# Reworked overflow-expert passes and y-row stores in the hierarchical MoE: unrolled extra passes, earlier gathers, stores issued from the scalar queue

A Trainium2 kernel in raw Bass, reviewed for correctness before it was run.

## The reference

~~~python
import math
import jax, jax.numpy as jnp
from jax import lax
import numpy as np
D_MODEL = 1024
BATCH = 1
SEQ = 512
DEPTH = 2
DEC_BATCH = 8
DEC_SEQ = 4
PAST_LEN = 1024
PAGE_SIZE = 128
N_ATTN_LAYERS = (DEPTH + 1) // 2
N_CONV_LAYERS = DEPTH // 2
A_WIDTH = D_MODEL // 2
HD_A = 64
H_A = A_WIDTH // (2 * HD_A)
DK_A = 2 * HD_A
DV_A = 2 * HD_A
B_WIDTH = D_MODEL - A_WIDTH
CONV_B_WIDTH = 31
C_WIDTH = D_MODEL
CONV_C_WIDTH = 3
IN_EVEN = 3 * A_WIDTH + 2 * B_WIDTH
N_GROUPS = 4
EXPERTS_PER_GROUP = 8
N_EXPERTS = N_GROUPS * EXPERTS_PER_GROUP
TOP_K_IN_GROUP = 2
F_EXPERT = 512
MOE_BLOCK = 128
Q_BLOCK = 128
ALIBI_MAX = 8.0
EPS = 1e-6
NEG_BIG = -1e30
kernel_name = 'hybrid_diffattn_conformer_shortconv_hmoe_step'
def rmsnorm(x, g):
    x32 = x.astype(jnp.float32)
    y = x32 * lax.rsqrt(jnp.mean(x32 * x32, axis=-1, keepdims=True) + EPS)
    return (y * g.astype(jnp.float32)).astype(x.dtype)
def layernorm(x, g, b):
    x32 = x.astype(jnp.float32)
    mu = jnp.mean(x32, axis=-1, keepdims=True)
    xc = x32 - mu
    y = xc * lax.rsqrt(jnp.mean(xc * xc, axis=-1, keepdims=True) + EPS)
    return (y * g.astype(jnp.float32) + b.astype(jnp.float32)).astype(x.dtype)
def causal_dwconv(u, buf, w):
    xp = jnp.concatenate([buf.astype(u.dtype), u], axis=1)
    y = lax.conv_general_dilated(xp, w.astype(u.dtype), window_strides=(1,), padding='VALID',
                                 dimension_numbers=('NWC', 'WIO', 'NWC'), feature_group_count=u.shape[-1])
    new_buf = xp[:, xp.shape[1] - (w.shape[0] - 1):]
    return y, new_buf
def ada_mod(c, w, b):
    return jnp.split(jax.nn.silu(c) @ w + b, 6, axis=-1)
def modulate(x, g, shift, scale):
    return rmsnorm(x, g) * (1 + scale[:, None, :]) + shift[:, None, :]
def diff_attn_core(q, k, v, q_pos, k_pos, lam):
    slopes = jnp.exp2(-ALIBI_MAX * jnp.arange(1, H_A + 1, dtype=jnp.float32) / H_A)
    dist = (q_pos[:, None] - k_pos[None, :]).astype(jnp.float32)
    bias = -slopes[:, None, None] * jnp.abs(dist)
    causal = dist >= 0
    scale = HD_A ** -0.5
    def attn_map(qa, ka):
        s = jnp.einsum('bqhd,bkhd->bhqk', qa, ka).astype(jnp.float32) * scale + bias
        return jax.nn.softmax(jnp.where(causal, s, NEG_BIG), axis=-1)
    p = attn_map(q[..., :HD_A], k[..., :HD_A]) - lam * attn_map(q[..., HD_A:], k[..., HD_A:])
    return jnp.einsum('bhqk,bkhd->bqhd', p.astype(v.dtype), v)
def even_mixer(h, k_past, v_past, conv_buf, w_in, q_gain, k_gain, lam_q1, lam_k1, lam_q2, lam_k2,
               lam_init, sub_gain, cb_w, cb_b, cb_ln_g, cb_ln_b, w_out):
    bn, t, _ = h.shape
    proj = h @ w_in
    q, k, v, ga, gb = jnp.split(proj, [A_WIDTH, 2 * A_WIDTH, 3 * A_WIDTH, 3 * A_WIDTH + B_WIDTH], axis=-1)
    q = rmsnorm(q.reshape(bn, t, H_A, 2, HD_A), q_gain).reshape(bn, t, H_A, DK_A)
    k = rmsnorm(k.reshape(bn, t, H_A, 2, HD_A), k_gain).reshape(bn, t, H_A, DK_A)
    v = v.reshape(bn, t, H_A, DV_A)
    lam = (jnp.exp(jnp.sum((lam_q1 * lam_k1).astype(jnp.float32)))
           - jnp.exp(jnp.sum((lam_q2 * lam_k2).astype(jnp.float32))) + lam_init)
    if k_past is None:
        pos = jnp.arange(t, dtype=jnp.int32)
        nb = t // Q_BLOCK
        qb = jnp.moveaxis(q.reshape(bn, nb, Q_BLOCK, H_A, DK_A), 1, 0)
        pb = pos.reshape(nb, Q_BLOCK)
        ob = lax.map(lambda a: diff_attn_core(a[0], k, v, a[1], pos, lam), (qb, pb))
        o = jnp.moveaxis(ob, 0, 1).reshape(bn, t, H_A, DV_A)
    else:
        past = k_past.shape[1]
        k_all = jnp.concatenate([k_past.astype(k.dtype), k], axis=1)
        v_all = jnp.concatenate([v_past.astype(v.dtype), v], axis=1)
        k_pos = jnp.arange(past + t, dtype=jnp.int32)
        q_pos = past + jnp.arange(t, dtype=jnp.int32)
        o = diff_attn_core(q, k_all, v_all, q_pos, k_pos, lam)
    o = (rmsnorm(o, sub_gain) * (1.0 - lam_init)).reshape(bn, t, A_WIDTH)
    u = ga * jax.nn.sigmoid(gb)
    cv, new_buf = causal_dwconv(u, conv_buf, cb_w)
    cv = jax.nn.silu(layernorm(cv + cb_b, cb_ln_g, cb_ln_b))
    out = jnp.concatenate([o, cv], axis=-1) @ w_out
    return out, k, v, new_buf
def odd_mixer(h, conv_buf, w_in, conv_w, w_out):
    bg, cg, hx = jnp.split(h @ w_in, 3, axis=-1)
    y, new_buf = causal_dwconv(cg * hx, conv_buf, conv_w)
    return (bg * y) @ w_out, new_buf
def hier_moe(x, w_group, b_group, w_router, b_router, w_gate_up, w_down):
    bn, t, d = x.shape
    xf = x.reshape(-1, d)
    n = xf.shape[0]
    g_logits = (xf @ w_group).astype(jnp.float32) + b_group
    g_idx = jnp.argmax(g_logits, axis=-1)
    g_w = jnp.take_along_axis(jax.nn.softmax(g_logits, axis=-1), g_idx[:, None], axis=-1)
    e_logits = ((xf @ w_router).astype(jnp.float32) + b_router).reshape(n, N_GROUPS, EXPERTS_PER_GROUP)
    e_in_group = jnp.take_along_axis(e_logits, g_idx[:, None, None], axis=1)[:, 0]
    top_v, top_i = lax.top_k(e_in_group, TOP_K_IN_GROUP)
    weights = g_w * jax.nn.softmax(top_v, axis=-1)
    expert = (g_idx[:, None] * EXPERTS_PER_GROUP + top_i).reshape(-1).astype(jnp.int32)
    nk = n * TOP_K_IN_GROUP
    order = jnp.argsort(expert)
    e_sorted = expert[order]
    tok_sorted = order // TOP_K_IN_GROUP
    w_sorted = weights.reshape(-1)[order]
    sizes = jnp.bincount(expert, length=N_EXPERTS).astype(jnp.int32)
    padded = ((sizes + MOE_BLOCK - 1) // MOE_BLOCK) * MOE_BLOCK
    pad_end = jnp.cumsum(padded)
    pad_start = pad_end - padded
    start = jnp.cumsum(sizes) - sizes
    dest = pad_start[e_sorted] + jnp.arange(nk, dtype=jnp.int32) - start[e_sorted]
    n_blocks = (nk + MOE_BLOCK - 1) // MOE_BLOCK + N_EXPERTS
    xp = jnp.zeros((n_blocks * MOE_BLOCK, d), x.dtype).at[dest].set(xf[tok_sorted])
    block_e = jnp.minimum(jnp.searchsorted(pad_end, jnp.arange(n_blocks, dtype=jnp.int32) * MOE_BLOCK, side='right'),
                          N_EXPERTS - 1)
    def expert_block(a):
        xb, e = a
        gate, up = jnp.split(xb @ w_gate_up[e], 2, axis=-1)
        return (jax.nn.silu(gate) * up) @ w_down[e]
    yp = lax.map(expert_block, (xp.reshape(n_blocks, MOE_BLOCK, d), block_e)).reshape(-1, d)
    y = jax.ops.segment_sum(yp[dest] * w_sorted[:, None].astype(x.dtype), tok_sorted, num_segments=n)
    return y.reshape(bn, t, d)
def setup_inputs(seed: int = 0) -> dict:
    key = jax.random.key(seed)
    ks = iter(jax.random.split(key, 40))
    f32 = jnp.float32
    def nrm(shape, scale):
        return jax.random.normal(next(ks), shape, f32) * scale
    def gain(shape):
        return 1.0 + nrm(shape, 0.05)
    n_pages = PAST_LEN // PAGE_SIZE
    n_pool = (DEC_BATCH * n_pages * 5) // 4
    d = D_MODEL
    inp = {}
    inp['x_prompt'] = nrm((BATCH, SEQ, d), 1.0)
    inp['x_sample'] = nrm((DEC_BATCH, DEC_SEQ, d), 1.0)
    inp['cache_k'] = nrm((N_ATTN_LAYERS, n_pool, PAGE_SIZE, H_A, DK_A), 1.0)
    inp['cache_v'] = nrm((N_ATTN_LAYERS, n_pool, PAGE_SIZE, H_A, DV_A), 1.0)
    inp['state_conv_b'] = nrm((N_ATTN_LAYERS, DEC_BATCH, CONV_B_WIDTH - 1, B_WIDTH), 0.5)
    inp['state_conv_c'] = nrm((N_CONV_LAYERS, DEC_BATCH, CONV_C_WIDTH - 1, C_WIDTH), 0.5)
    inp['page_table'] = jax.random.permutation(next(ks), n_pool)[: DEC_BATCH * n_pages].reshape(
        DEC_BATCH, n_pages).astype(jnp.int32)
    inp['c_prompt'] = nrm((BATCH, d), 1.0)
    inp['c_sample'] = nrm((DEC_BATCH, d), 1.0)
    inp['norm_mix_g'] = gain((DEPTH, d))
    inp['norm_ffn_g'] = gain((DEPTH, d))
    inp['w_ada'] = nrm((DEPTH, d, 6 * d), 0.02)
    inp['b_ada'] = nrm((DEPTH, 6 * d), 0.01)
    inp['w_in_a'] = nrm((N_ATTN_LAYERS, d, IN_EVEN), d ** -0.5)
    inp['q_norm_g'] = gain((N_ATTN_LAYERS, 2, HD_A))
    inp['k_norm_g'] = gain((N_ATTN_LAYERS, 2, HD_A))
    inp['lam_q1'] = nrm((N_ATTN_LAYERS, HD_A), 0.1)
    inp['lam_k1'] = nrm((N_ATTN_LAYERS, HD_A), 0.1)
    inp['lam_q2'] = nrm((N_ATTN_LAYERS, HD_A), 0.1)
    inp['lam_k2'] = nrm((N_ATTN_LAYERS, HD_A), 0.1)
    inp['subln_g'] = gain((N_ATTN_LAYERS, DV_A))
    inp['convb_w'] = nrm((N_ATTN_LAYERS, CONV_B_WIDTH, 1, B_WIDTH), CONV_B_WIDTH ** -0.5)
    inp['convb_b'] = nrm((N_ATTN_LAYERS, B_WIDTH), 0.01)
    inp['convb_ln_g'] = gain((N_ATTN_LAYERS, B_WIDTH))
    inp['convb_ln_b'] = nrm((N_ATTN_LAYERS, B_WIDTH), 0.01)
    inp['w_out_a'] = nrm((N_ATTN_LAYERS, A_WIDTH + B_WIDTH, d), (A_WIDTH + B_WIDTH) ** -0.5)
    inp['w_in_c'] = nrm((N_CONV_LAYERS, d, 3 * C_WIDTH), d ** -0.5)
    inp['convc_w'] = nrm((N_CONV_LAYERS, CONV_C_WIDTH, 1, C_WIDTH), CONV_C_WIDTH ** -0.5)
    inp['w_out_c'] = nrm((N_CONV_LAYERS, C_WIDTH, d), C_WIDTH ** -0.5)
    inp['w_group'] = nrm((DEPTH, d, N_GROUPS), d ** -0.5)
    inp['b_group'] = nrm((DEPTH, N_GROUPS), 0.01)
    inp['w_router'] = nrm((DEPTH, d, N_EXPERTS), d ** -0.5)
    inp['b_router'] = nrm((DEPTH, N_EXPERTS), 0.01)
    inp['w_gate_up'] = nrm((DEPTH, N_EXPERTS, d, 2 * F_EXPERT), d ** -0.5)
    inp['w_down'] = nrm((DEPTH, N_EXPERTS, F_EXPERT, d), F_EXPERT ** -0.5)
    return inp
def reference(x_prompt, x_sample, cache_k, cache_v, state_conv_b, state_conv_c, page_table, c_prompt, c_sample,
              norm_mix_g, norm_ffn_g, w_ada, b_ada, w_in_a, q_norm_g, k_norm_g, lam_q1, lam_k1, lam_q2, lam_k2,
              subln_g, convb_w, convb_b, convb_ln_g, convb_ln_b, w_out_a, w_in_c, convc_w, w_out_c,
              w_group, b_group, w_router, b_router, w_gate_up, w_down):
    xp, xs = x_prompt, x_sample
    bp, bs = xp.shape[0], xs.shape[0]
    k_p, v_p, k_s, v_s, cb_p, cb_s, cc_p, cc_s = [], [], [], [], [], [], [], []
    for l in range(DEPTH):
        sh1p, sc1p, g1p, sh2p, sc2p, g2p = ada_mod(c_prompt, w_ada[l], b_ada[l])
        sh1s, sc1s, g1s, sh2s, sc2s, g2s = ada_mod(c_sample, w_ada[l], b_ada[l])
        hp = modulate(xp, norm_mix_g[l], sh1p, sc1p)
        hs = modulate(xs, norm_mix_g[l], sh1s, sc1s)
        i = l // 2
        if l % 2 == 0:
            lam_init = 0.8 - 0.6 * math.exp(-0.3 * l)
            prm = (w_in_a[i], q_norm_g[i], k_norm_g[i], lam_q1[i], lam_k1[i], lam_q2[i], lam_k2[i], lam_init,
                   subln_g[i], convb_w[i], convb_b[i], convb_ln_g[i], convb_ln_b[i], w_out_a[i])
            zero_buf = jnp.zeros((bp, CONV_B_WIDTH - 1, B_WIDTH), xp.dtype)
            op, kp_new, vp_new, bufp = even_mixer(hp, None, None, zero_buf, *prm)
            k_past = cache_k[i][page_table].reshape(bs, -1, H_A, DK_A)
            v_past = cache_v[i][page_table].reshape(bs, -1, H_A, DV_A)
            os_, ks_new, vs_new, bufs = even_mixer(hs, k_past, v_past, state_conv_b[i], *prm)
            k_p.append(kp_new)
            v_p.append(vp_new)
            k_s.append(ks_new)
            v_s.append(vs_new)
            cb_p.append(bufp)
            cb_s.append(bufs)
        else:
            zero_buf = jnp.zeros((bp, CONV_C_WIDTH - 1, C_WIDTH), xp.dtype)
            op, bufp = odd_mixer(hp, zero_buf, w_in_c[i], convc_w[i], w_out_c[i])
            os_, bufs = odd_mixer(hs, state_conv_c[i], w_in_c[i], convc_w[i], w_out_c[i])
            cc_p.append(bufp)
            cc_s.append(bufs)
        xp = xp + g1p[:, None, :] * op
        xs = xs + g1s[:, None, :] * os_
        hp = modulate(xp, norm_ffn_g[l], sh2p, sc2p)
        hs = modulate(xs, norm_ffn_g[l], sh2s, sc2s)
        moe_prm = (w_group[l], b_group[l], w_router[l], b_router[l], w_gate_up[l], w_down[l])
        xp = xp + g2p[:, None, :] * hier_moe(hp, *moe_prm)
        xs = xs + g2s[:, None, :] * hier_moe(hs, *moe_prm)
    return (xp, xs, jnp.stack(k_p), jnp.stack(v_p), jnp.stack(k_s), jnp.stack(v_s),
            jnp.stack(cb_p), jnp.stack(cb_s), jnp.stack(cc_p), jnp.stack(cc_s))
_drawn_inputs = setup_inputs
def setup_inputs(seed=0):
    import zlib
    import numpy as np
    out = dict(_drawn_inputs(seed))
    spreads = {}
    factors = {'q_norm_g': 3.147,
     'subln_g': 2.814,
     'convb_b': 8.0,
     'convb_ln_b': 25.515,
     'b_group': 24.671,
     'b_router': 14.873,
     'convb_ln_g': 3.912}
    for name, (base, spread) in spreads.items():
        noise = np.random.default_rng([zlib.crc32(name.encode()), seed]).standard_normal(out[name].shape)
        drawn = base * np.exp(spread * noise) if base else spread * noise
        out[name] = __import__('jax').numpy.asarray(drawn.astype(out[name].dtype))
    for name, factor in factors.items():
        out[name] = (out[name] * factor).astype(out[name].dtype)
    return out
~~~

## The kernel before

This version passed the check below.

Parts that the change does not touch are left out, as marked.

~~~python
from contextlib import ExitStack
import numpy as np
import concourse.bass as bass
from concourse import mybir
F32 = mybir.dt.float32
I32 = mybir.dt.int32
ALU = mybir.AluOpType
ACT = mybir.ActivationFunctionType
AX = mybir.AxisListType.X
P = 128
D = 1024
KD = D // P
TP, NSEQ, TS = 512, 8, 4
NS = NSEQ * TS
T = TP + NS
NT = TP // P + 1
LS = NT - 1
H, HD = 4, 64
PAST, PAGE = 1024, 128
NPG = PAST // PAGE
BW = 31
PAD = BW - 1
E, G, EG = 32, 4, 8
FE = 512
CAP = 64
NB = -(-T // CAP)
PAIRS = E // 2
XTRA = 2 * (2 * T // CAP)
XR = -(-(E + XTRA + NB - 1) * CAP // P) * P
BIG = 1e30
EPS = 1e-6
LAM_INIT = 0.2
NR = E + G
MODS = 6
SLOT = 4096
NSLOT = 6
C_ID, C_ONE, C_UP, C_I32, C_I32M, C_GRPM, C_I32N, C_ROW, C_FAR, C_PASS, C_EPS, C_SEL, NC = (
    np.cumsum([0, P, P, P, E, E, E, NT * E, E, E, NB - 1, 1, 2 * 4 * H]).tolist())
def expert_of(n):
    return EG * (n % G) + n // G
def constants():
# ... lines 42 to 51 left out
    c[:, C_I32N:C_I32N + NT * E] = np.where(tok[:, :, None] < T, expert_of(turn) - 99, -1).reshape(P, -1)
    c[:, C_ROW:C_ROW + E] = CAP * turn
    c[:, C_FAR:C_FAR + E] = E * CAP - CAP - CAP * turn
    c[:, C_PASS:C_PASS + NB - 1] = CAP * np.arange(1, NB)
    c[:, C_EPS] = EPS
    r = np.arange(8 * H)
# ... lines 58 to 60 left out
def slot_numbers():
    return np.tile(np.arange(NB * CAP, dtype=np.float32), (P, 1))
# ... lines 63 to 77 left out
W_PRM, W_C, W_LAM = 0, 512, 1536
W_U, W_US, W_CV, W_V, W_RAW, W_SG = 0, 2168, 3256, 5432, 7992, 9528
W_N = W_SG + T
W_PT, W_E = W_RAW, W_CV
W_QB, W_S, W_PS, W_KT, W_QC, W_QN = 2168, 3256, 4312, 7992, 9016, 9144
W_SQ, W_RN = W_CV, W_V
W_VP, W_CG, W_Y3, W_VS, W_VK, W_VN, W_ST, W_SO = 0, 514, 1602, 2146, 2530, 2546, 3072, 4096
W_AP, W_BP, W_AS, W_BS = 0, 1024, 2048, 3072
R_LG, R_ME, R_HOT, R_CC, R_CUM, R_T, R_M2, R_PR, R_MH, R_TH, R_EX = (
    4096, 4280, 4440, 4760, 4920, 5112, 5272, 5432, 5592, 5912, 6168)
W_XG, W_XT, W_HH, W_HT, W_Y = 0, 2048, 4096, 4608, 5120
W_XG2, W_XT2, W_HH2, W_HT2, W_Y2, W_G2 = 6144, 7168, 7680, 7936, 8192, 8704
W_ROW = 2048
W_YB, W_G, W_GS = 2048, 6200, 7224
W_RA, W_RB = 9760, 9400
assert W_RA + KD * NS <= W_N and W_RB + KD * NS <= W_RA and R_EX + 6 * 48 <= W_RB and W_G2 + D <= W_RA
def hybrid_step(nc, a, o):
    with ExitStack() as ctx:
        def sb(name, shape, dt=F32):
            return ctx.enter_context(nc.sbuf_tensor(name, shape, dt))
        def sem(name):
            return ctx.enter_context(nc.semaphore(name))
        ring = sb("ring", [P, NSLOT, SLOT])
        X = sb("X", [P, NT, D])
        Hb = sb("Hb", [P, NT, D])
        hT = sb("hT", [P, KD, T])
        W = sb("W", [P, W_N])
        C = sb("C", [P, NC])
# ... lines 106 to 120 left out
        ps = ctx.enter_context(nc.psum_tensor("ps", [P, 8, 512], F32))
        x_dram = nc.dram_tensor("x_rows", (XR, D), F32).ap()
# ... lines 123 to 130 left out
        def w(at, *dims, rows=P):
            v = W[0:rows, at:at + int(np.prod(dims))]
            if len(dims) == 1:
                return v
            n = "abcd"[:len(dims)]
            return v.rearrange(f"p ({' '.join(n)}) -> p {' '.join(n)}", **dict(zip(n, dims)))
        def bank(b, *dims, rows=P, at=0):
            v = ps[0:rows, b, at:at + int(np.prod(dims))]
            if len(dims) == 1:
                return v
# ... lines 141 to 145 left out
        QT = hflat[:, 0:H * T].rearrange("p (h t) -> p h t", h=H)
        KT = hflat[:, H * T:2 * H * T].rearrange("p (h t) -> p h t", h=H)
# ... lines 148 to 150 left out
        xg, xT = w(W_XG, 2, D), w(W_XT, 2, KD, P)
        hh, hhT, yh = w(W_HH, 2, 256), w(W_HT, 2, 2, P), w(W_Y, 2, 512)
        xg2, xT2 = w(W_XG2, D, rows=CAP), w(W_XT2, KD, CAP)
        hh2, hhT2, yh2 = w(W_HH2, 256), w(W_HT2, 2, P), w(W_Y2, 512)
        tflat = hT[:, :, :].rearrange("p c t -> p (c t)")
        def y_pair(i, k):
# ... lines 157 to 162 left out
            return tflat[0:r, D * (1 + k):D * (2 + k)]
        def y_rows(at):
            return x_dram[at, :].rearrange("s (z c) -> z s c", z=2)
        def rows(i):
            return P if i < LS else NS
        def toks(i):
            return slice(P * i, P * i + rows(i))
        def mod(l, m):
            return modT[:, MODS * KD * l + KD * m:MODS * KD * l + KD * m + KD, :]
# ... lines 172 to 174 left out
        S = {n: sem(n) for n in (
# ... lines 176 to 187 left out
        L = {n: sem(n) for n in per_layer}
        def layer_wait(eng, l, name, n):
            eng.wait_ge(L[name], per_layer[name] * l + n)
        M = {n: sem("m_" + n) for n in "xt_mm xa_ok xd_ok g0_mm gu_mm silu_ok h_ok ht_mm ht_ok down_mm y_ok".split()}
        x_in, y_out = ([sem(f"{n}{j}") for j in range(2)] for n in ("x_rows_in", "y_rows_out"))
        y_in = [sem(f"y_pair_in{i}") for i in range(NT)]
        F = {n: sem("f_" + n) for n in "gathered products act dve stored".split()}
        AHEAD = 2
        seq = 16 * NPG
        in0 = [80 + 4 * seq] * 4 + [96, 80]
        in1 = [in0[s] + 16 * PAIRS + (32 if s < 2 else 16) for s in range(NSLOT)]
        base_in = [in0, in1]
        def linker(eng, name):
            n = [0]
            def link(ins):
                n[0] += 1
                ins.then_inc(S[name], 1)
                eng.wait_ge(S[name], n[0])
            return link
        def meet(eng, k):
            eng.drain().then_inc(phase_end, 1)
            eng.wait_ge(phase_end, 4 * (k + 1))
        def done(l, n):
            return n + (E * l + AHEAD + 1)
        def pdone(l, p):
            return p + (PAIRS * l + AHEAD + 1)
        def further(eng, l, e, one_pass):
            passes = eng.value_load(tab[l][0:1, 0, bass.ds(e, 1)], min_val=1, max_val=NB)
            with eng.If(passes > 1):
                before = eng.value_load(tab[l][0:1, 1, bass.ds(e, 1)], min_val=0, max_val=XTRA - 1)
                with eng.Fori(1, NB) as b:
                    with eng.If(passes > b):
                        one_pass(before + b)
                    eng.nop()
                eng.nop()
            eng.nop()
        def each_expert(eng, step):
            def quad(q, last=False):
                step(4 * q, 0, 2 * q, 0)
                step(4 * q + 1, 1, 2 * q, 0, nxt=(1, q, 2 * q + 1))
                step(4 * q + 2, 0, 2 * q + 1, 1)
                step(4 * q + 3, 1, 2 * q + 1, 1, nxt=None if last else (0, q + 1, 2 * q + 2))
            with eng.Fori(0, E // 4 - 1) as q:
                quad(q)
            quad(E // 4 - 1, last=True)
        def carry(eng):
            eng.sem_inc(S["carried"], 1)
        block = ctx.enter_context(nc.Block())
        @block.sync
        def _(sp):
            def load(s, src):
                sp.dma_start(ring[:, s, :].rearrange("p (k n) -> p k n", k=KD), src).then_inc(slot_in[s], 16)
            ada = a["w_ada"].rearrange("l (k p) n -> l p k n", p=P)
            with sp.Fori(0, 2) as l:
                with sp.Fori(0, 2) as h:
                    for s in range(NSLOT):
                        sp.wait_ge(slot_free[s], 2 * l + h + 1)
                        load(s, ada[l, :, :, bass.ds(h * (3 * D) + 512 * s, 512)])
            wina = a["w_in_a"][0].rearrange("(k p) n -> p k n", p=P)
            for s, col in enumerate((3, 4, 0, 1, 2)):
# ... lines 248 to 256 left out
            sp.wait_ge(S["tok_mm"], 2 * NT)
            with sp.Fori(0, 4) as it:
                for s in range(4):
                    sp.wait_ge(S["page_in"], 16)
                    sp.wait_ge(slot_free[s], it + 5)
                    for g in range(NPG):
                        page = sp.value_load(pgt[0:1, bass.ds(it * (2 * NPG) + (s // 2) * NPG + g, 1)],
                                             min_val=0, max_val=a["cache_k"].shape[1] - 1)
                        sp.dma_start(ring[:, s, 512 * g:512 * g + 512],
# ... lines 266 to 268 left out
            def experts(l):
                gu = a["w_gate_up"][l].rearrange("e (k p) n -> e p k n", p=P)
                dn = a["w_down"][l].rearrange("e (k p) n -> e p k n", p=P)
                def part(e, j, k):
                    src = gu[e, :, 4 * k:4 * k + 4, :] if k < 2 else dn[e, :, :, :]
                    sp.dma_start(ring[:, 3 * j + k, :].rearrange("p (k n) -> p k n", k=4), src).then_inc(
                        slot_in[3 * j + k], 16)
                for s in range(NSLOT):
                    if l == 0 and s < 4:
                        sp.wait_ge(slot_free[s], 9)
                    elif l == 0:
                        layer_wait(sp, 0, "wo_mm", NT if s == 5 else 2 * NT)
                    elif s < 2:
                        layer_wait(sp, 1, "wo_mm", NT * (s + 1))
                    else:
                        sp.wait_ge(S["bch_mm"], 4 * (s // 3 + 1))
                    part(EG * (s // 3), s // 3, s % 3)
                def rows_in(p, j):
                    sp.wait_ge(M["xt_mm"], pdone(l, p - 2))
                    sp.dma_start(xg[:, j, :], x_dram[bass.ds(P * p, P), :]).then_inc(x_in[j], 16)
                def rows_out(n, j):
                    sp.wait_ge(M["y_ok"], done(l, n))
                    sp.dma_start(y_rows(bass.ds(CAP * n, CAP)), yh[:, j, :]).then_inc(y_out[j], 16)
                def step(n, j, e, pair=None):
                    sp.wait_ge(M["g0_mm"], done(l, n))
                    part(e, j, 0)
                    sp.wait_ge(M["gu_mm"], done(l, n))
                    part(e, j, 1)
                    if pair is not None:
                        rows_in(*pair)
                    sp.wait_ge(M["down_mm"], done(l, n))
                    part(e, j, 2)
                    if not (isinstance(n, int) and n == 0):
                        rows_out(n - 1, 1 - j)
                layer_wait(sp, l, "disp", 32 * NT)
                rows_in(0, 0)
                rows_in(1, 1)
                step(0, 0, 2 * EG, pair=(2, 0))
                def quad(q, last=False):
                    step(4 * q + 1, 1, 3 * EG + q)
                    step(4 * q + 2, 0, q + 1, pair=(2 * q + 3, 1))
                    step(4 * q + 3, 1, EG + q + 1)
                    step(4 * q + 4, 0, 2 * EG + q + 1, pair=None if last else (2 * q + 4, 0))
                with sp.Fori(0, 6) as q:
                    quad(q)
                quad(6, last=True)
                step(E - 3, 1, E - 1)
                rows_out(E - 3, 1)
            def slots_done(l, n):
                for k, name in enumerate(("g0_mm", "gu_mm", "down_mm")):
                    sp.wait_ge(M[name], done(l, n))
                    yield k
            experts(0)
            winc = a["w_in_c"][0].rearrange("(k p) n -> p k n", p=P)
            for j in range(2):
                for k in slots_done(0, E - 2 + j):
                    col = D * k + 512 * j
                    load(3 * j + k, winc[:, :, col:col + 512])
            woutc = a["w_out_c"][0].rearrange("(k p) n -> p k n", p=P)
            sp.wait_ge(S["bch_mm"], 4)
            for s in range(2):
                load(s, woutc[:, :, 512 * s:512 * s + 512])
            experts(1)
        @block.tensor
        def _(pe):
            mm, tr = nc.tensor.matmul, nc.tensor.transpose
            def tile8(s):
                return ring[:, s, :].rearrange("p (k n) -> p k n", k=KD)
            for n in ("xt_mm", "g0_mm", "gu_mm", "ht_mm", "down_mm"):
                pe.sem_inc(M[n], AHEAD)
            pe.wait_ge(S["params_in"], 16 * 26)
            tr(ps[:, 6, 0:96], W[0:96, 0:P], ident[0:96, 0:96])
            tr(ps[:, 6, 96:165], W[0:69, P:2 * P], ident[0:69, 0:69])
            tr(ps[:, 6, 165:289], W[0:124, 2 * P:3 * P], ident[0:124, 0:124]).then_inc(S["prm_tr"], 1)
            pe.wait_ge(S["c_silu"], 1)
            for c in range(KD):
                x = tr(ps[:, 7, 9 * c:9 * c + 9], W[0:9, W_C + P * c:W_C + P * c + P], ident[0:9, 0:9])
            x.then_inc(S["c_tr"], 1)
            pe.wait_ge(S["c_ev"], 1)
            def row_turns(it, s):
                n = NSLOT * it + s
                pe.wait_ge(S["row_ok"], n + 1)
                pe.wait_ge(S["ada_ev"], n + 1)
                carry(pe)
                for m in range(4):
                    x = tr(ps[:, 2 + s % 2, 9 * m:9 * m + 9], w(W_ROW, 2, 4, P, rows=9)[:, s % 2, m, :], ident[0:9, 0:9])
                x.then_inc(S["row_tr"], 1)
            pe.sem_inc(S["row_tr"], 2)
            for s in range(NSLOT):
                pe.sem_inc(slot_free[s], 1)
            with pe.Fori(0, 4) as it:
                for s in range(NSLOT):
                    pe.wait_ge(slot_in[s], 16 * it + 16)
# ... lines 362 to 491 left out
            meet(pe, 3)
            pe.sem_inc(S["sp_s"], 1)
            pe.sem_inc(S["sp_pt"], 1)
            def key_turns(sk, q):
                for g in range(4):
                    at = 512 * (4 * (q // 4) + g) + P * (q % 4)
                    x = tr(ps[:, 3 + q % 2, P * g:P * g + P], ring[:, sk, at:at + P], ident)
                x.then_inc(S["sp_kt"], 1)
            with pe.Fori(0, 4) as it:
                for b in range(2):
                    sk, sv, n = 2 * b, 2 * b + 1, 2 * it + b
# ... lines 503 to 543 left out
            def ffn(l, k0):
# ... lines 545 to 571 left out
                def gate_up(xt, j, half, signal):
                    for k in range(4 * half, 4 * half + 4):
                        at = ring[:, 3 * j + half, D * (k % 4):D * (k % 4) + D].rearrange("p (g f) -> p g f", g=2)
                        for z in range(2):
                            x = mm(ps[CAP * z:CAP * z + CAP, 2 + j, :], xt[:, k, :], at[:, :, 256 * z:256 * z + 256],
                                   start=(k == 0), stop=(k == KD - 1))
                    x.then_inc(signal, 1)
# ... lines 579 to 582 left out
                def down(ht, j, signal):
                    for k in range(FE // P):
                        for z in range(2):
                            at = D * k + 512 * z
                            x = mm(ps[CAP * z:CAP * z + CAP, 5 + j, :], ht[:, k % 2, CAP * (k // 2):CAP * (k // 2) + CAP],
                                   ring[:, 3 * j + 2, at:at + 512], start=(k == 0), stop=(k == FE // P - 1))
                    x.then_inc(signal, 1)
                def pair_turns(lane, count, p):
                    pe.wait_ge(x_in[lane], count * 16 + (16 * (PAIRS // 2) * l + 16))
                    pe.wait_ge(M["xa_ok"], pdone(l, p - 1))
                    pe.wait_ge(M["xd_ok"], pdone(l, p - 1))
                    carry(pe)
                    for k in range(KD):
                        x = tr(ps[:, k // 4, P * (k % 4):P * (k % 4) + P], xg[:, lane, P * k:P * k + P], ident)
# ... lines 597 to 599 left out
                def step(n, j, p, lane, nxt=None):
                    def one_pass(c):
                        pe.wait_ge(F["gathered"], c * 16)
                        pe.wait_ge(M["xa_ok"], pdone(l, p))
                        carry(pe)
                        for k in range(KD):
                            x = tr(ps[:, 0, CAP * k:CAP * k + CAP], xg2[:, P * k:P * k + P], ident[0:CAP, 0:CAP])
                        x.then_inc(F["products"], 1)
                        pe.wait_ge(F["act"], c * 2 - 1)
                        pe.wait_ge(M["h_ok"], done(l, n - 2))
                        landed(j, 0, p)
                        carry(pe)
                        gate_up(xT2, j, 0, S["carried"])
                        landed(j, 1, p)
                        carry(pe)
                        gate_up(xT2, j, 1, F["products"])
                        pe.wait_ge(F["dve"], c * 3 - 2)
                        pe.wait_ge(M["ht_ok"], done(l, n - 2))
                        h_turns(hh2, j, F["products"])
                        pe.wait_ge(F["dve"], c * 3 - 1)
                        pe.wait_ge(M["y_ok"], done(l, n - 2))
                        landed(j, 2, p)
                        down(hhT2, j, F["products"])
                        pe.wait_ge(F["dve"], c * 3)
                        pe.wait_ge(F["act"], c * 2)
                    further(pe, l, n, one_pass)
                    pe.wait_ge(M["xa_ok"], pdone(l, p))
                    pe.wait_ge(M["xd_ok"], pdone(l, p))
                    pe.wait_ge(M["h_ok"], done(l, n - 2))
                    xt = xT[:, lane, :, CAP * j:CAP * j + CAP]
                    landed(j, 0, p)
                    carry(pe)
                    gate_up(xt, j, 0, M["g0_mm"])
                    landed(j, 1, p)
                    carry(pe)
                    gate_up(xt, j, 1, M["gu_mm"])
                    if nxt is not None:
                        pair_turns(*nxt)
                    pe.wait_ge(M["h_ok"], done(l, n))
                    pe.wait_ge(M["ht_ok"], done(l, n - 2))
                    carry(pe)
                    h_turns(hh[:, j, :], j, M["ht_mm"])
                    landed(j, 2, p)
                    pe.wait_ge(M["ht_ok"], done(l, n))
                    pe.wait_ge(M["y_ok"], done(l, n - 2))
                    carry(pe)
                    down(hhT[:, j], j, M["down_mm"])
                pair_turns(0, 0, 0)
# ... lines 648 to 673 left out
                tr(ps[0:2, c // 4, P * (c % 4):P * (c % 4) + P], vK[:, c, :], ident)
            for c in range(KD):
                x = tr(ps[0:NS, 2 + c // 4, P * (c % 4):P * (c % 4) + P], vN[:, c, :], ident)
            x.then_inc(S["vo_tr"], 1)
            spread(1, 1, mod(1, 2), 4).then_inc(L["gate_mm"], 1)
            pe.wait_ge(S["vo_ok"], 4)
            out_proj(1, zT, (0, 1), (in1[0], in1[1]))
            meet(pe, 11)
            ffn(1, 12)
        @block.scalar
        def _(act):
            fn = nc.scalar.activation
            def copy(out, src, **k):
                return fn(out, src, ACT.Copy, **k)
            def ld(dst, src):
                act.dma_start(dst, src).then_inc(S["params_in"], 16)
            for n in ("xa_ok", "silu_ok", "y_ok"):
                act.sem_inc(M[n], AHEAD)
            for j in range(2):
                act.sem_inc(y_out[j], 16)
            ld(W[0:1, W_C:W_C + D], a["c_prompt"])
            ld(W[1:9, W_C:W_C + D], a["c_sample"])
            ld(C[:, :], a["consts"])
            ld(W[0:96, 0:P], a["b_ada"].rearrange("l (m p) -> (l m) p", p=P))
            at = 0
            for v in (a["norm_mix_g"].rearrange("l (c p) -> (l c) p", p=P), a["norm_ffn_g"].rearrange("l (c p) -> (l c) p", p=P),
                      a["convb_b"].rearrange("l (c p) -> (l c) p", p=P), a["convb_ln_g"].rearrange("l (c p) -> (l c) p", p=P),
                      a["convb_ln_b"].rearrange("l (c p) -> (l c) p", p=P), a["subln_g"],
                      a["convc_w"].rearrange("l w o (c p) -> (l w o c) p", p=P)):
                ld(W[at:at + v.shape[0], P:2 * P], v)
                at += v.shape[0]
            ld(W[0:124, 2 * P:3 * P], a["convb_w"].rearrange("l w o (c p) -> (l w o c) p", p=P))
            act.dma_start(X[:, 0:4, :], a["x_prompt"][0].rearrange("(i p) d -> p i d", p=P)).then_inc(S["x_in"], 16)
            act.dma_start(X[0:NS, LS, :], a["x_sample"].rearrange("s t d -> (s t) d")).then_inc(S["x_in"], 16)
            act.dma_start(pgt[:, :], a["page_table"].rearrange("s g -> (s g)").rearrange("(o n) -> o n", o=1)).then_inc(
                S["page_in"], 16)
            for q, n in enumerate(("q_norm_g", "k_norm_g")):
                ld(qkg[:, q, :], a[n].rearrange("l m d -> l (m d)").to_broadcast([P, P]))
            for q, n in enumerate(("lam_q1", "lam_k1", "lam_q2", "lam_k2")):
                ld(w(W_LAM, 4, HD)[:, q, :], a[n].to_broadcast([P, HD]))
            for l in range(2):
# ... lines 715 to 723 left out
            fn(lamw[:, 2:4], lamw[:, 0:2], ACT.Exp).then_inc(S["lam_exp"], 1)
            with act.Fori(0, 4) as it:
                for s in range(NSLOT):
                    n = NSLOT * it + s
# ... lines 728 to 818 left out
            act.dma_start(w(0, H * TP), a["prompt_bias"]).then_inc(S["bias_in"], 16)
            act.dma_start(x_dram.rearrange("(n p) d -> p n d", p=P), X[:, 0:1, :].to_broadcast([P, XR // P, D])).then_inc(
                S["rows_set"], 16)
            e = w(W_E, 4, TP)
# ... lines 823 to 829 left out
            for u in range(4 * H):
# ... lines 831 to 833 left out
                act.wait_ge(S["at_tr"], u + 1)
                if i == 0 and h >= 1:
                    act.wait_ge(S["at_o"], h)
                copy(w(W_PT, 4, TP)[:, 0:i + 1, P * i:P * i + P], bank(4 + u % 2, i + 1, P)).then_inc(S["at_pt"], 1)
# ... lines 838 to 841 left out
            act.dma_start(w(0, PAST + NSEQ * NS, rows=32), a["sample_bias"]).then_inc(S["bias_in"], 16)
            with act.Fori(0, 4) as it:
                for b in range(2):
                    n = 2 * it + b
# ... lines 846 to 868 left out
            def ffn(l, k0):
# ... lines 870 to 872 left out
                    r = NS if n % 2 else P
                    for z in range(2):
                        copy(w(at + 512 * z, 512, rows=r), ps[0:r, 2 * n + z, :]).then_inc(L["bc_ev"], 1)
                for c in range(0, KD, 2):
                    layer_wait(act, l, "tr2", c + 1)
                    copy(hT[:, c, 0:TP], ps[:, c % 4, :]).then_inc(L["ev2a"], 1)
                layer_wait(act, l, "r_dif", 1)
                fn(st[:, 56:76], st[:, 56:76], ACT.Exp)
                fn(st[:, 76:81], st[:, 76:81], ACT.Exp).then_inc(L["r_exp"], 1)
                meet(act, k0)
                gates(l, "gate2", w(W_G2, D), tflat[0:NS, 0:D])
                def flat(x):
                    return x.rearrange("p a b -> p (a b)")
                def pair_turned(lane, count, p):
                    act.wait_ge(M["xt_mm"], pdone(l, p))
                    act.wait_ge(M["gu_mm"], done(l, 2 * p - 3))
                    carry(act)
                    copy(flat(xT[:, lane, 0:4, :]), ps[:, 0, :]).then_inc(M["xa_ok"], 1)
                def step(n, j, p, lane, nxt=None):
                    def one_pass(c):
                        act.wait_ge(F["products"], c * 4 - 3)
                        copy(flat(xT2), ps[:, 0, :]).then_inc(F["act"], 1)
                        act.wait_ge(F["products"], c * 4 - 2)
                        fn(hh2, ps[:, 2 + j, 0:256], ACT.Silu).then_inc(F["act"], 1)
                    further(act, l, n, one_pass)
                    act.wait_ge(M["gu_mm"], done(l, n))
                    act.wait_ge(M["ht_mm"], done(l, n - 2))
                    carry(act)
                    fn(hh[:, j, :], ps[:, 2 + j, 0:256], ACT.Silu).then_inc(M["silu_ok"], 1)
                    if nxt is not None:
                        pair_turned(*nxt)
                    act.wait_ge(M["down_mm"], done(l, n))
                    act.wait_ge(y_out[j], p * 16 + (16 * PAIRS * l + 16))
                    carry(act)
                    copy(yh[:, j, :], ps[:, 5 + j, :]).then_inc(M["y_ok"], 1)
                pair_turned(0, 0, 0)
                each_expert(act, step)
                for j in range(2):
                    n = E - 2 + j
                    act.wait_ge(M["y_ok"], done(l, n))
                    act.dma_start(y_rows(slice(CAP * n, CAP * n + CAP)), yh[:, j, :]).then_inc(y_out[j], 16)
                meet(act, k0 + 1)
                for i in range(NT):
                    act.wait_ge(y_in[i], 32 * (l + 1))
                    ya = y_pair(i, 0)
                    fn(ya, ya, ACT.Copy, scale=wts[0:rows(i), 0, i:i + 1]).then_inc(L["y_w1"], 1)
            ffn(0, 7)
            meet(act, 9)
            act.dma_start(w(W_ST, D, rows=16), a["state_conv_c"][0].rearrange("s t c -> (s t) c")).then_inc(S["vs_in"], 16)
            norm(1)
            norm_ev(1)
            for c in range(KD):
                act.wait_ge(S["bch_mm"], c + 1)
                if c >= 2:
                    act.wait_ge(S["z_ok"], c - 1)
                g = w(W_CG, 2, T)[:, c % 2, :]
                copy(g[:, 0:TP], ps[:, 4 * (c % 2) + 1, :]).then_inc(S["cg_ok"], 1)
                copy(g[:, TP:T], ps[:, 4 * (c % 2) + 3, NS:2 * NS]).then_inc(S["cg_ok"], 1)
            meet(act, 10)
            act.wait_ge(S["vo_tr"], 1)
            for z in range(2):
# ... lines 934 to 949 left out
        def _(dve):
# ... lines 951 to 955 left out
            for n in ("xd_ok", "h_ok", "ht_ok"):
                dve.sem_inc(M[n], AHEAD)
            v.memset(st[:, :], 1.0).then_inc(S["stats_set"], 1)
            dve.wait_ge(S["params_in"], 16 * 26)
# ... lines 960 to 972 left out
            def norm(l):
# ... lines 974 to 976 left out
                for i in range(2, NT):
                    ts(Hb[0:rows(i), i, :], X[0:rows(i), i, :], st[0:rows(i), 16 + i:17 + i], None,
                       ALU.mult).then_inc(L["xn_d"], 1)
            dve.sem_inc(S["ada_ev"], 2)
            with dve.Fori(0, 4) as it:
                for s in range(NSLOT):
                    dve.wait_ge(S["row_tr"], NSLOT * it + (s + 3))
                    tt(modT[:, bass.ds(it * 24 + 4 * s, 4), :], bank(2 + s % 2, 4, 9),
                       b3(bT[:, bass.ds(it * 24 + 4 * s, 4)], 9), ALU.add).then_inc(S["ada_ev"], 1)
            dve.wait_ge(S["ada_ev"], 4 * NSLOT + 2)
            norm(0)
# ... lines 988 to 1083 left out
            for h in range(H):
                for m in range(2):
                    link(v.tensor_copy(qb[HD * m:HD * m + HD, :, h, 8 * h + 4 * m:8 * h + 4 * m + 4],
                                       QT[HD * m:HD * m + HD, h, TP:T].rearrange("p (s t) -> p s t", t=TS)))
            dve.sem_inc(S["sp_d"], 8)
            dve.sem_inc(S["sp_ov"], 1)
            dve.wait_ge(S["bias_in"], 32)
            sb_ = w(W_S, PAST + NS, rows=32)
            bs = w(0, PAST + NSEQ * NS, rows=32)
            with dve.Fori(0, 4) as it:
                for b in range(2):
                    n = 2 * it + b
                    dve.wait_ge(slot_free[2 - 2 * b], it + (5 + b))
                    v.tensor_copy(w(W_QC, 4 * 32), qb.rearrange("p s h c -> p s (h c)")[:, bass.ds(n, 1), :].rearrange(
                        "p o c -> p (o c)")).then_inc(S["sp_q"], 1)
                    for q in range(1, 2 * H, 2):
# ... lines 1100 to 1103 left out
                    dve.wait_ge(S["sp_pt"], n + 1)
                    carry(dve)
                    for half in range(2):
                        v.tensor_tensor_reduce(out=sb_[:, 512 * half:512 * half + 512], in0=ps[0:32, half, :],
                                               in1=bs[:, 512 * half:512 * half + 512], scale=1.0, scalar=-3e38,
                                               op0=ALU.add, op1=ALU.max, accum_out=st[0:32, half:half + 1]).then_inc(S["sp_d"], 1)
                    tt(sb_[:, PAST:PAST + NS], ps[0:32, 2, 0:NS], bs[:, bass.ds(n * NS + PAST, NS)], ALU.add).then_inc(
                        S["sp_d"], 1)
                    dve.wait_ge(S["sp_d"], 8 * n + 11)
# ... lines 1113 to 1121 left out
                    dve.wait_ge(slot_free[2 * b + 1], it + 6)
                    v.tensor_copy(hT[:, 0:H, bass.ds(n * TS + TP, TS)], bank(6, H, TS)).then_inc(S["sp_ov"], 1)
            meet(dve, 4)
            dve.wait_ge(S["on_root"], H + 1)
# ... lines 1126 to 1145 left out
            def ffn(l, k0):
# ... lines 1147 to 1202 left out
                layer_wait(dve, l, "cnt_mm", 1)
                link(tt(w(R_TH, E, NB - 1), b3(ps[:, 6, E * NT:E * NT + E], NB - 1),
                        C[:, C_PASS:C_PASS + NB - 1].unsqueeze(1).to_broadcast([P, E, NB - 1]), ALU.is_gt))
                link(tt(pr, bank(6, NT, E), C[:, C_ROW:C_ROW + E].unsqueeze(1).to_broadcast([P, NT, E]), ALU.add))
                link(v.tensor_reduce(ex[:, 16:48], w(R_TH, E, NB - 1), AX, ALU.add))
                have = ex
                for b, to in ((1, pa), (2, pb), (4, pa), (8, pb), (16, pa)):
                    link(tt(to[:, 16:48], have[:, 16:48], have[:, 16 - b:48 - b], ALU.add))
                    have = to
                link(stt(out=bef, in0=pa[:, 16:48], scalar=late[:, 0:1], in1=ex[:, 16:48], op0=ALU.add,
                         op1=ALU.subtract))
                link(stt(out=far, in0=bef, scalar=float(CAP), in1=C[:, C_FAR:C_FAR + E], op0=ALU.mult, op1=ALU.add))
                link(stt(out=t1, in0=bank(6, NT, E), scalar=float(CAP), in1=far.unsqueeze(1).to_broadcast([P, NT, E]),
                         op0=ALU.is_ge, op1=ALU.mult))
                link(tt(pr, pr, t1, ALU.add))
# ... lines 1218 to 1222 left out
                v.tensor_copy(tab[l][:, 1, :], bef[0:1, :]).then_inc(L["bounds"], 1)
                repeat(mod(l, 5))
                layer_wait(dve, l, "r_exp", 1)
                gs, w1, w2 = st[:, 81:86], wts[:, 0, :], wts[:, 1, :]
                link(v.tensor_reduce(gs, st[:, 56:76].rearrange("p (i g) -> p i g", g=G), AX, ALU.add))
                link(stt(out=w1, in0=st[:, 76:81], scalar=1.0, in1=gs, op0=ALU.add, op1=ALU.mult))
                link(v.reciprocal(w1, w1))
                link(tt(w2, w1, st[:, 76:81], ALU.mult))
                meet(dve, k0)
                def flat(x):
                    return x.rearrange("p a b -> p (a b)")
                def pair_turned(lane, count, p):
                    dve.wait_ge(M["xt_mm"], pdone(l, p))
                    dve.wait_ge(M["gu_mm"], done(l, 2 * p - 3))
                    carry(dve)
                    v.tensor_copy(flat(xT[:, lane, 4:8, :]), ps[:, 1, :]).then_inc(M["xd_ok"], 1)
                def step(n, j, p, lane, nxt=None):
                    def one_pass(c):
                        dve.wait_ge(F["act"], c * 2)
                        tt(hh2, hh2, ps[:, 2 + j, 256:512], ALU.mult).then_inc(F["dve"], 1)
                        dve.wait_ge(F["products"], c * 4 - 1)
                        v.tensor_copy(flat(hhT2), ps[:, 4 + 3 * j, 0:256]).then_inc(F["dve"], 1)
                        dve.wait_ge(F["products"], c * 4)
                        v.tensor_copy(yh2, ps[:, 5 + j, :]).then_inc(F["dve"], 1)
                    further(dve, l, n, one_pass)
                    dve.wait_ge(M["silu_ok"], done(l, n))
                    tt(hh[:, j, :], hh[:, j, :], ps[:, 2 + j, 256:512], ALU.mult).then_inc(M["h_ok"], 1)
                    if nxt is not None:
                        pair_turned(*nxt)
                    dve.wait_ge(M["ht_mm"], done(l, n))
                    dve.wait_ge(M["down_mm"], done(l, n - 2))
                    carry(dve)
                    v.tensor_copy(flat(hhT[:, j]), ps[:, 4 + 3 * j, 0:256]).then_inc(M["ht_ok"], 1)
                pair_turned(0, 0, 0)
                each_expert(dve, step)
                meet(dve, k0 + 1)
                for i in range(NT):
                    ya, yb = y_pair(i, 0), y_pair(i, 1)
                    layer_wait(dve, l, "y_w1", i + 1)
                    link(stt(out=ya, in0=yb, scalar=wts[0:rows(i), 1, i:i + 1], in1=ya, op0=ALU.mult, op1=ALU.add))
                    tt(ya, ya, w(W_G2, D) if i < LS else tflat[0:NS, 0:D], ALU.mult).then_inc(L["y_mul"], 1)
            ffn(0, 7)
            meet(dve, 9)
# ... lines 1266 to 1296 left out
        def _(pool):
# ... lines 1298 to 1329 left out
            meet(pool, 6)
            def ffn(l, k0):
                layer_wait(pool, l, "bc_ev", 8)
                for i in range(NT):
                    layer_wait(pool, l, "h_mul", i + 1)
                    hv = Hb[0:rows(i), i, :]
                    g.tensor_tensor(hv, hv, w(W_BP if i < LS else W_BS, D, rows=rows(i)), ALU.add).then_inc(
                        L["h_ok"], 1)
                layer_wait(pool, l, "h_ok", NT)
                layer_wait(pool, l, "idx_ok", 1)
                for i in range(NT):
                    for k in range(2):
                        g.indirect_dma_start(out=x_dram, out_offset=bass.IndirectOffsetOnAxis(
                            ap=idx[0:rows(i), k, i:i + 1], axis=0), in_=Hb[0:rows(i), i, :], in_offset=None,
                            bounds_check=XR - 1, oob_is_err=False).then_inc(L["disp"], 16)
                layer_wait(pool, l, "disp", 32 * NT)
                layer_wait(pool, l, "bounds", 1)
                meet(pool, k0)
                def step(n, j, p, lane, nxt=None):
                    def one_pass(c):
                        at = bass.ds(c * CAP + (E - 1) * CAP, CAP)
                        pool.dma_start(xg2, x_dram[at, :]).then_inc(F["gathered"], 16)
                        pool.wait_ge(F["dve"], c * 3)
                        carry(pool)
                        pool.dma_start(y_rows(at), yh2).then_inc(F["stored"], 16)
                        pool.wait_ge(F["stored"], c * 16)
                        carry(pool)
                    further(pool, l, n, one_pass)
                each_expert(pool, step)
                for j in range(2):
                    pool.wait_ge(y_out[j], 16 * PAIRS * (l + 1) + 16)
                meet(pool, k0 + 1)
                for i in range(NT):
                    for k in range(2):
                        g.indirect_dma_start(out=y_pair(i, k), out_offset=None, in_=x_dram,
                                             in_offset=bass.IndirectOffsetOnAxis(ap=idx[0:rows(i), k, i:i + 1], axis=0),
                                             bounds_check=XR - 1, oob_is_err=False).then_inc(y_in[i], 16)
                for i in range(NT):
                    layer_wait(pool, l, "y_mul", i + 1)
                    xv = X[0:rows(i), i, :]
                    g.tensor_tensor(xv, xv, y_pair(i, 0), ALU.add).then_inc(L["y_add"], 1)
            ffn(0, 7)
            meet(pool, 9)
            meet(pool, 10)
            out_add(1)
            meet(pool, 11)
            ffn(1, 12)
_INS = ["x_prompt", "x_sample", "cache_k", "cache_v", "state_conv_b", "state_conv_c", "page_table", "c_prompt",
# ... lines 1378 to 1380 left out
_OUTS = [("y_prompt", (1, TP, D)), ("y_sample", (NSEQ, TS, D)), ("k_prompt", (1, 1, TP, H, P)),
# ... lines 1382 to 1384 left out
def kernel(**inputs):
    import concourse.bacc as _bacc
    from concourse.bass_utils import run_bass_kernel_spmd as _run
    nc = _bacc.Bacc("TRN2", target_bir_lowering=False, num_devices=1)
    arrays, a = {}, {}
    given = {n: inputs[n] for n in _INS}
    given.update(consts=constants(), prompt_bias=prompt_bias(), sample_bias=sample_bias(), slot_numbers=slot_numbers())
    for name, x in given.items():
        x = np.ascontiguousarray(x)
        arrays[f"in_{name}_dram"] = x
        a[name] = nc.dram_tensor(f"in_{name}_dram", x.shape, mybir.dt.from_np(x.dtype), kind="ExternalInput").ap()
    o = {name: nc.dram_tensor(f"out_{name}_dram", shape, F32, kind="ExternalOutput").ap() for name, shape in _OUTS}
# ... lines 1397 to 1400 left out
~~~

## The change

The change shortens the extra passes run by experts that hold more than 64 rows. The first two extra passes are unrolled ahead of the loop. The pool engine may now gather the next pass's rows as soon as the transposes of the previous pass are done. All y-row stores, main and extra, move to the scalar engine, so the sync engine only streams weights and rows. Pre-charged `products` and `stored` counters let the first pass use the same wait formulas as later ones.

~~~diff
--- before.py
+++ after.py
@@ -214,11 +214,17 @@
         def further(eng, l, e, one_pass):
             passes = eng.value_load(tab[l][0:1, 0, bass.ds(e, 1)], min_val=1, max_val=NB)
             with eng.If(passes > 1):
                 before = eng.value_load(tab[l][0:1, 1, bass.ds(e, 1)], min_val=0, max_val=XTRA - 1)
-                with eng.Fori(1, NB) as b:
-                    with eng.If(passes > b):
-                        one_pass(before + b)
+                one_pass(before + 1)
+                with eng.If(passes > 2):
+                    one_pass(before + 2)
+                    with eng.If(passes > 3):
+                        with eng.Fori(3, NB) as b:
+                            with eng.If(passes > b):
+                                one_pass(before + b)
+                            eng.nop()
+                        eng.nop()
                     eng.nop()
                 eng.nop()
             eng.nop()
         def each_expert(eng, step):
@@ -285,11 +291,8 @@
                     part(EG * (s // 3), s // 3, s % 3)
                 def rows_in(p, j):
                     sp.wait_ge(M["xt_mm"], pdone(l, p - 2))
                     sp.dma_start(xg[:, j, :], x_dram[bass.ds(P * p, P), :]).then_inc(x_in[j], 16)
-                def rows_out(n, j):
-                    sp.wait_ge(M["y_ok"], done(l, n))
-                    sp.dma_start(y_rows(bass.ds(CAP * n, CAP)), yh[:, j, :]).then_inc(y_out[j], 16)
                 def step(n, j, e, pair=None):
                     sp.wait_ge(M["g0_mm"], done(l, n))
                     part(e, j, 0)
                     sp.wait_ge(M["gu_mm"], done(l, n))
@@ -297,10 +300,8 @@
                     if pair is not None:
                         rows_in(*pair)
                     sp.wait_ge(M["down_mm"], done(l, n))
                     part(e, j, 2)
-                    if not (isinstance(n, int) and n == 0):
-                        rows_out(n - 1, 1 - j)
                 layer_wait(sp, l, "disp", 32 * NT)
                 rows_in(0, 0)
                 rows_in(1, 1)
                 step(0, 0, 2 * EG, pair=(2, 0))
@@ -312,9 +313,8 @@
                 with sp.Fori(0, 6) as q:
                     quad(q)
                 quad(6, last=True)
                 step(E - 3, 1, E - 1)
-                rows_out(E - 3, 1)
             def slots_done(l, n):
                 for k, name in enumerate(("g0_mm", "gu_mm", "down_mm")):
                     sp.wait_ge(M[name], done(l, n))
                     yield k
@@ -335,8 +335,9 @@
             def tile8(s):
                 return ring[:, s, :].rearrange("p (k n) -> p k n", k=KD)
             for n in ("xt_mm", "g0_mm", "gu_mm", "ht_mm", "down_mm"):
                 pe.sem_inc(M[n], AHEAD)
+            pe.sem_inc(F["products"], 4)
             pe.wait_ge(S["params_in"], 16 * 26)
             tr(ps[:, 6, 0:96], W[0:96, 0:P], ident[0:96, 0:96])
             tr(ps[:, 6, 96:165], W[0:69, P:2 * P], ident[0:69, 0:69])
             tr(ps[:, 6, 165:289], W[0:124, 2 * P:3 * P], ident[0:124, 0:124]).then_inc(S["prm_tr"], 1)
@@ -690,8 +691,9 @@
             for n in ("xa_ok", "silu_ok", "y_ok"):
                 act.sem_inc(M[n], AHEAD)
             for j in range(2):
                 act.sem_inc(y_out[j], 16)
+            act.sem_inc(F["stored"], 16)
             ld(W[0:1, W_C:W_C + D], a["c_prompt"])
             ld(W[1:9, W_C:W_C + D], a["c_sample"])
             ld(C[:, :], a["consts"])
             ld(W[0:96, 0:P], a["b_ada"].rearrange("l (m p) -> (l m) p", p=P))
@@ -889,12 +891,15 @@
                     carry(act)
                     copy(flat(xT[:, lane, 0:4, :]), ps[:, 0, :]).then_inc(M["xa_ok"], 1)
                 def step(n, j, p, lane, nxt=None):
                     def one_pass(c):
-                        act.wait_ge(F["products"], c * 4 - 3)
+                        act.wait_ge(F["products"], c * 4 + 1)
                         copy(flat(xT2), ps[:, 0, :]).then_inc(F["act"], 1)
-                        act.wait_ge(F["products"], c * 4 - 2)
+                        act.wait_ge(F["products"], c * 4 + 2)
                         fn(hh2, ps[:, 2 + j, 0:256], ACT.Silu).then_inc(F["act"], 1)
+                        act.wait_ge(F["dve"], c * 3)
+                        carry(act)
+                        act.dma_start(y_rows(bass.ds(c * CAP + (E - 1) * CAP, CAP)), yh2).then_inc(F["stored"], 16)
                     further(act, l, n, one_pass)
                     act.wait_ge(M["gu_mm"], done(l, n))
                     act.wait_ge(M["ht_mm"], done(l, n - 2))
                     carry(act)
@@ -904,14 +909,13 @@
                     act.wait_ge(M["down_mm"], done(l, n))
                     act.wait_ge(y_out[j], p * 16 + (16 * PAIRS * l + 16))
                     carry(act)
                     copy(yh[:, j, :], ps[:, 5 + j, :]).then_inc(M["y_ok"], 1)
+                    act.wait_ge(M["y_ok"], done(l, n))
+                    carry(act)
+                    act.dma_start(y_rows(bass.ds(CAP * n, CAP)), yh[:, j, :]).then_inc(y_out[j], 16)
                 pair_turned(0, 0, 0)
                 each_expert(act, step)
-                for j in range(2):
-                    n = E - 2 + j
-                    act.wait_ge(M["y_ok"], done(l, n))
-                    act.dma_start(y_rows(slice(CAP * n, CAP * n + CAP)), yh[:, j, :]).then_inc(y_out[j], 16)
                 meet(act, k0 + 1)
                 for i in range(NT):
                     act.wait_ge(y_in[i], 32 * (l + 1))
                     ya = y_pair(i, 0)
@@ -1239,11 +1243,13 @@
                 def step(n, j, p, lane, nxt=None):
                     def one_pass(c):
                         dve.wait_ge(F["act"], c * 2)
                         tt(hh2, hh2, ps[:, 2 + j, 256:512], ALU.mult).then_inc(F["dve"], 1)
-                        dve.wait_ge(F["products"], c * 4 - 1)
+                        dve.wait_ge(F["products"], c * 4 + 3)
                         v.tensor_copy(flat(hhT2), ps[:, 4 + 3 * j, 0:256]).then_inc(F["dve"], 1)
-                        dve.wait_ge(F["products"], c * 4)
+                        dve.wait_ge(F["products"], c * 4 + 4)
+                        dve.wait_ge(F["stored"], c * 16)
+                        carry(dve)
                         v.tensor_copy(yh2, ps[:, 5 + j, :]).then_inc(F["dve"], 1)
                     further(dve, l, n, one_pass)
                     dve.wait_ge(M["silu_ok"], done(l, n))
                     tt(hh[:, j, :], hh[:, j, :], ps[:, 2 + j, 256:512], ALU.mult).then_inc(M["h_ok"], 1)
@@ -1346,15 +1352,11 @@
                 layer_wait(pool, l, "bounds", 1)
                 meet(pool, k0)
                 def step(n, j, p, lane, nxt=None):
                     def one_pass(c):
-                        at = bass.ds(c * CAP + (E - 1) * CAP, CAP)
-                        pool.dma_start(xg2, x_dram[at, :]).then_inc(F["gathered"], 16)
-                        pool.wait_ge(F["dve"], c * 3)
+                        pool.wait_ge(F["products"], c * 4 - 3)
                         carry(pool)
-                        pool.dma_start(y_rows(at), yh2).then_inc(F["stored"], 16)
-                        pool.wait_ge(F["stored"], c * 16)
-                        carry(pool)
+                        pool.dma_start(xg2, x_dram[bass.ds(c * CAP + (E - 1) * CAP, CAP), :]).then_inc(F["gathered"], 16)
                     further(pool, l, n, one_pass)
                 each_expert(pool, step)
                 for j in range(2):
                     pool.wait_ge(y_out[j], 16 * PAIRS * (l + 1) + 16)
~~~

## The check

The check is the build for the chip, then a run in the instruction-level simulator with its race detector on. The run must end, and the outputs must be finite and agree with the reference within bounds. The ways it can end:

A. it passes
B. a data race: two accesses to the same memory (SBUF, PSUM or DRAM) that nothing orders, a PSUM bank conflict among them
C. a semaphore race: a wait that different increments can meet, or an increment or clear that is not ordered with a wait and can change what the wait sees
D. deadlock or hang: instructions wait on each other for ever, whether the build finds the cycle, the simulator stops, or the run times out
E. NaN or inf turns up in an output or on the way
F. wrong values: finite, but they differ from the reference by more than the check allows
G. a read of memory that was never written or still holds another tile's data, or an access out of bounds
H. the build refuses the kernel: no space, an operand or instruction that the hardware rules do not allow, or a check of the builder such as low-precision accumulation
I. the chip stops the program with an error

## The review, before the run

**Control flow.** Pass indices are `before + 1`, then `before + 2` under `passes > 2`, then b = 3 to 8 in the loop. This is the same set as the old `Fori(1, NB)`. PE, ACT, DVE and Pool share `further`, so they agree on trips. The largest index allowed by the bounds is 33 + 8 = 41. Its rows end at (31 + 41 + 1)·64 = 4672, and XR is 4736.

**`F["products"]`.** PE adds 4 at the start and 4 per pass, so pass c signals 4c+1 to 4c+4. ACT waits for 4c+1 and 4c+2, DVE for 4c+3 and 4c+4. All match.

**`xg2`.** Pool waits `c * 4 - 3`, which is 4(c-1)+1, the end of the transposes in pass c-1. For c = 1 it needs 1 and finds 4. PE reached that point only after `gathered` was 16(c-1), so one gather is in flight at a time.

**`yh2` and `F["stored"]`.** DVE waits `stored >= c * 16` before writing. The pre-charge covers c = 1, and pass 2 needs 32, the first store's completion. ACT issues store c after `F["dve"] >= c * 3`. One store is in flight at a time, and only ACT and its DMAs increment the semaphore.

**`yh` and `y_out`.** For n = 2p + j, ACT waits 16p + 16·PAIRS·l + 16 before overwriting `yh[:, j, :]`, which is the previous store in that lane. It then waits for its own `y_ok` before the DMA. Pool's final wait of 16·PAIRS·(l+1)+16 counts every main store.

**Main x rows.** `rows_in` reads a pair. PE waits on `x_in`, and ACT waits on `xt_mm` before it ever stores over that pair. Safe.

**Deadlock.** ACT now waits for DVE's third step inside a pass. DVE needs both of ACT's earlier signals, PE's products and the previous store. None depends on what ACT does afterwards. PE's `y_ok` wait concerns expert n-2. No cycle.

**PSUM and other scratch.** Banks 0, 2+j, 4+3j and 5+j keep their old handshakes. PE still ends each pass on `dve >= 3c` and `act >= 2c`. Numerics and layouts do not change.

**Least trusted place: the last extra store of each layer.** The old Pool code ended every pass with `pool.wait_ge(F["stored"], c * 16)`. So every extra y row had landed before Pool reached `meet(pool, k0 + 1)` and the `indirect_dma_start(out=y_pair(i, k), ..., in_=x_dram, ...)` gathers.

That line is gone. The only remaining wait on `stored` is DVE's, and in pass c it proves store c-1. Suppose layer 0 runs K extra passes. `stored` should reach 16 + 16K, but the highest value waited for before the gathers is 16K. Store K has no waiter until a pass in layer 1, and layer 1's last store has none at all.

Pool's `y_out` waits are on other semaphores. The `drain` in `meet` idles ACT's pipeline and does not await its DMA. The overflow rows of pass K are real tokens, so `idx` sends the gathers to exactly those `x_dram` rows. That is a write and a read in DRAM with no ordering edge from a wait on `stored`.

The one possible cover is that later `y_out` stores leave from the same ACT queue. The Trainium skill's page "DMA: Bandwidth & Descriptors" says completion is not FIFO per issuing engine and that the completion semaphore is the order a kernel has. The kernel's separate `y_in` semaphore per tile and `x_in` and `y_out` per lane fit that discipline.

Extra passes should occur. There are 1088 assignments over 32 experts, an average of 34, skewed by biases and by the shift all prompt tokens share. Some experts should exceed 64. The values would probably still be right in simulated time, so the race detector is what would object.

Chances: A 0.25, B 0.63, C 0.04, D 0.03, E 0.01, F 0.01, G 0.01, H 0.015, I 0.005.

Forecast: B

## The result

The version failed with a semaphore race.

~~~text
SemaphoreRace: The program ends on core 0 but no engine of the core is ordered after these semaphore increments. Wait for each on core 0 before the program ends (a plain Pool drain also waits for Pool's own DMAs):
  semaphore $249 f_stored: Activation (I-10062) (incremented it to 192)
~~~

## The repair

A later version passed the same check. Against the failing version:

~~~diff
--- before.py
+++ after.py
@@ -1354,18 +1354,21 @@
                 def step(n, j, p, lane, nxt=None):
                     def one_pass(c):
                         pool.wait_ge(F["products"], c * 4 - 3)
                         carry(pool)
                         pool.dma_start(xg2, x_dram[bass.ds(c * CAP + (E - 1) * CAP, CAP), :]).then_inc(F["gathered"], 16)
                     further(pool, l, n, one_pass)
                 each_expert(pool, step)
                 for j in range(2):
                     pool.wait_ge(y_out[j], 16 * PAIRS * (l + 1) + 16)
+                before = pool.value_load(tab[l][0:1, 1, E - 1:E], min_val=0, max_val=XTRA - 1)
+                passes = pool.value_load(tab[l][0:1, 0, E - 1:E], min_val=1, max_val=NB)
+                pool.wait_ge(F["stored"], (before + passes) * 16)
                 meet(pool, k0 + 1)
                 for i in range(NT):
                     for k in range(2):
                         g.indirect_dma_start(out=y_pair(i, k), out_offset=None, in_=x_dram,
                                              in_offset=bass.IndirectOffsetOnAxis(ap=idx[0:rows(i), k, i:i + 1], axis=0),
                                              bounds_check=XR - 1, oob_is_err=False).then_inc(y_in[i], 16)
                 for i in range(NT):
                     layer_wait(pool, l, "y_mul", i + 1)
                     xv = X[0:rows(i), i, :]
~~~

## Why

**The fault.** The semaphore `F["stored"]` receives an increment that nothing waits for. The change moved the extra-pass store from Pool to ACT: `act.dma_start(y_rows(bass.ds(c * CAP + (E - 1) * CAP, CAP)), yh2).then_inc(F["stored"], 16)`. With it went Pool's closing wait in the same pass, `pool.wait_ge(F["stored"], c * 16)`.

Two other lines shift the count. `act.sem_inc(F["stored"], 16)` charges the semaphore once at the start, so store c brings it to 16 + 16c. The only wait left is DVE's `dve.wait_ge(F["stored"], c * 16)`, placed before pass c overwrites `yh2`. It asks for 16c, which proves store c−1 and never store c. Each store is therefore confirmed only if another pass follows.

**The arithmetic of the message.** The tool names Activation and the value 192, and 192 = 16 + 16·11. The last store is the one with c = 11. The pass index runs on across layers, because `bef` adds `late` to the prefix sum and nothing shown resets the semaphore, so the two layers held eleven extra passes together.

DVE's last wait on `stored`, in pass 11, was for 176. The step from 176 to 192 has no waiter. No pass 12 exists, and after layer 1 no line touches `stored`. At the program's end no engine is ordered after that increment, and this is what the report states.

The other joins do not help. Pool's `y_out` waits concern different semaphores. The message says a plain Pool drain also waits for Pool's own DMAs, but this store is now issued by Activation.

**The repair.** It loads `before` and `passes` for the last expert in turn, `E - 1`, and adds `pool.wait_ge(F["stored"], (before + passes) * 16)`. That expert makes `passes - 1` extra passes, so the last index so far is `before + passes - 1`. Its store brings the semaphore to 16 + 16·(before + passes − 1) = 16·(before + passes). If the last expert has none, `passes` is 1 and the formula still gives the preceding total. At the end of layer 1 in the failing run's count this is 12·16 = 192, exactly the increment named.

All three added lines serve this wait, and the diff holds nothing else. The passing run shows that they suffice for this check. The unrolled passes, the `products` charge of 4, the earlier `xg2` gather and the main stores on ACT remain as they were, so none of them is the cause.

**Cure, not silence.** The wait stands before `meet(pool, k0 + 1)` in both layers. It therefore also orders the last extra store ahead of the `indirect_dma_start(out=y_pair(i, k), out_offset=None, in_=x_dram, ...)` gathers that read those rows. A single wait at the very end of the program would answer only the message printed (not run).

**Not settled.** By the code, the last extra store of a layer and the gathers after it also had no wait on `stored` for that store between them. The report shows no data race over `x_dram`, and nothing shown says why the detector raised none. How the eleven passes split between the layers is not shown either.

## On a chip

Not settled. No wait asks for the last overflow store before the gathers; if it had not landed, they would take old row contents as expert output, and nothing in the code would notice. The Trainium skill's page "DMA: Bandwidth & Descriptors" says that completion is not FIFO per issuing engine, because a later DMA may use fewer DMA engines than an earlier one. It also says that a semaphore increment lands only after every earlier write from its DMA engine. The main stores that follow on ACT have access patterns of the same shape, so by that page's rule they should use the same DMA engines, and Pool's `y_out` waits may cover the store by this accident. No chip run is shown.

## The review in hindsight

The review found the cause and chose another letter. It quoted the removed `pool.wait_ge(F["stored"], c * 16)`, computed 16 + 16K against a highest wait of 16K, and wrote that "layer 1's last store has none at all". That is the reported fault, with eleven passes counted over both layers (the review's K counts layer 0 alone).

The step that went wrong is the forecast drawn from this. After "That is a write and a read in DRAM with no ordering edge" it concluded that "the race detector is what would object", assumed that the detector would report the memory pair, and gave C only 0.04. Its own count already held a finding that depends on no overlap of addresses: the last increment of a semaphore with no wait after it, up to the program's end. A DMA's increment that no engine is ordered after when the program ends is reported as a semaphore race, case C.

The expectation that some experts exceed 64 rows was right, since 192 implies eleven extra passes. The handshakes it closed for `products`, `xg2`, `yh` and `y_out` are unchanged in the version that passed.

## What to carry to other kernels

When a store's completion wait moves to just before the buffer's next use, the last store loses its waiter; write down the final value of the semaphore and find the wait that asks for it. A pre-charge shifts that final value by one store, so a wait of `c * 16` that used to prove store c then proves store c−1. Moving a DMA to another engine can also lose cover, since the tool credits a plain Pool drain with Pool's own DMAs. A DMA's semaphore increment that no engine is ordered after when the program ends fails this check by itself, whether or not a data race is reported.
